# A change to a kernel

A Trainium2 kernel in raw Bass. Each change is traced through the code before it is run; then its result is given, and at the end why.

## The inputs

From the reference program:

~~~python
D_MODEL = 1024
BATCH = 1
SEQ = 512
DEPTH = 1
PLE_DIM = 256
MIX_WIDTH = D_MODEL
ATTN_WIDTH = MIX_WIDTH // 2
SGU_WIDTH = MIX_WIDTH - ATTN_WIDTH
HEAD_DIM = 64
N_ATTN_HEADS = ATTN_WIDTH // HEAD_DIM
N_SGU_GROUPS = 4
SGU_GROUP_DIM = SGU_WIDTH // N_SGU_GROUPS
SGU_CHUNK = 128
DILATION_PAIRS = ((128, 1), (512, 4), (2048, 16))
QBLK = 128
D_FF = ((8 * D_MODEL + 3 * 256 - 1) // (3 * 256)) * 256
PROJ_COLS = 3 * ATTN_WIDTH + 2 * SGU_WIDTH
EPS = 1e-6
NEG = -1e30
DEPTH_2 = 2
N_MIXERS = 2
N_A_LAYERS = (DEPTH_2 + 1) // 2
N_B_LAYERS = DEPTH_2 // 2
Q_BLOCK = 128
SB_HEADS = 16
SB_HEAD_DIM = D_MODEL // SB_HEADS
DSA_HEADS = 16
DSA_LATENT = 128
DSA_V_DIM = D_MODEL // DSA_HEADS
IDX_HEADS = 8
IDX_DIM = 64
TOPK_MAX = 256
DSA_IN = DSA_HEADS * DSA_LATENT + DSA_LATENT + IDX_HEADS * IDX_DIM + IDX_DIM + IDX_HEADS
NUM_BUCKETS = 32
MAX_DISTANCE = 128
FFN_DIM = 2816
CONV_W = 3
RMS_EPS = 1e-6
NEG_2 = -1e30
_drawn_inputs = setup_inputs
def setup_inputs(seed=0):
    out = dict(first_inputs(seed))
    for name, value in second_inputs(seed + 1).items():
        if name != "x":
            out[name + "_2"] = value
    return out
def setup_inputs(seed=0):
    import zlib
    import numpy as np
    out = dict(_drawn_inputs(seed))
    spreads = {}
    factors = {'sgu_ln_g': 3.478,
     'sgu_ln_b': 6.822,
     'b_pe_gate': 8.0,
     'ada_b_2': 6.372,
     'norm_mix_2': 6.356,
     'norm_ffn_2': 4.896,
     'dsa_q_norm_2': 8.0,
     'dsa_k_norm_2': 8.0,
     'rel_bias_2': 5.067,
     'ffn_conv_b_2': 8.0}
    for name, (base, spread) in spreads.items():
        noise = np.random.default_rng([zlib.crc32(name.encode()), seed]).standard_normal(out[name].shape)
        drawn = base * np.exp(spread * noise) if base else spread * noise
        out[name] = __import__('jax').numpy.asarray(drawn.astype(out[name].dtype))
    for name, factor in factors.items():
        out[name] = (out[name] * factor).astype(out[name].dtype)
    return out
~~~

## The kernel

This version passes the check below. Parts that the changes do not touch are left out, as marked.

~~~python
from contextlib import ExitStack
import math
import numpy as np
import concourse.bass as bass
from concourse import mybir
F32 = mybir.dt.float32
F32R = mybir.dt.float32r
BF16 = mybir.dt.bfloat16
U32 = mybir.dt.uint32
ACT = mybir.ActivationFunctionType
ALU = mybir.AluOpType
P = 128
S = 512
D = 1024
DC = D // P
TT = S // P
# ... lines 17 to 20 left out
FC = FF // P
# ... lines 22 to 24 left out
IDX_HEADS, IDX_DIM = 8, 64
TOPK = 128
# ... lines 27 to 30 left out
BLOCK = D
RAW = 4
SPLIT = 4
X_PARTS = 4
MOD = 6 * DC
# ... lines 36 to 39 left out
AHEAD = 2
# ... lines 41 to 44 left out
START, _n = {}, 0
for _name, _count in PHASES:
    START[_name] = _n
# ... lines 48 to 55 left out
for _name, _eng, _count in TILES:
# ... lines 57 to 59 left out
TOKENS_AT = {"z": 0, "bv": 3}
SPLITS = [("pre_mix", 8), ("sgu", 4), ("attn", 4), ("pre_ffn", 8), ("down1", FC), ("p", 2), ("pe_gate", 8), ("mix0", 8),
          ("battn", 8), ("ffn0", 8), ("down2", FC), ("mix1", 8), ("dattn", 8), ("ffn1", 8), ("down3", FC)]
SPLIT_AT, _n = {}, 0
# ... lines 64 to 75 stand in the diff
NORM_CHUNKS = {name: sum(groups) for name, groups in NORM_GROUPS.items()}
SQUARE_AT, GROUP_AT, ADDED_AT, _k, _g = {}, {}, {}, 0, 0
for _name, _groups in NORM_GROUPS.items():
    SQUARE_AT[_name], GROUP_AT[_name], ADDED_AT[_name] = _k, _g, _k - _g
    _k, _g = _k + sum(_groups), _g + len(_groups)
def square_place(name, c):
    before = 0
# ... lines 83 to 91 left out
        ("dsa_q_norm_2", 1), ("dsa_k_norm_2", 1), ("conv", 2 * FC * 8)]
VEC, _n = {}, 0
for _name, _count in VECS:
# ... lines 95 to 101 stand in the diff
    def sb(name, shape, dt=F32, stack=None):
        return (stack or ctx).enter_context(nc.sbuf_tensor(name, shape, dt))
    def sem(name):
        return ctx.enter_context(nc.semaphore(name))
    with ctx:
        x = sb("x", [P, DC, S])
        a_hi = sb("a_hi", [P, DC, S], F32R)
        a_lo = sb("a_lo", [P, DC, S], F32R)
        raw = sb("raw", [P, RAW, BLOCK])
        w_hi = sb("w_hi", [P, SPLIT, BLOCK], F32R)
        w_lo = sb("w_lo", [P, SPLIT, BLOCK], F32R)
        big = sb("big", [P, 24, S])
        tmp = sb("tmp", [P, 4, S])
        with ExitStack() as first:
# ... lines 116 to 124 stand in the diff
        rms = sb("rms", [P, 5, TT])
        first_rstd = sb("first_rstd", [P, TT])
        first_rows = sb("first_rows", [P, S])
        vecs = sb("vecs", [P, N_VECS])
# ... lines 129 to 136 stand in the diff
        ada_part = sb("ada_part", [P, ADA_TURN])
        n_stat = 2 * D_HEADS * TT
        neg_max = sb("neg_max", [P, n_stat])
# ... lines 140 to 162 left out
        bank = [ctx.enter_context(nc.psum_tensor(f"bank{i}", [P, S], F32)) for i in range(6)]
        last_banks = ctx.enter_context(nc.psum_tensor("bank6", [P, 2, S], F32))
        bank += [last_banks[:, i, :] for i in range(2)]
        rstd_bank = bank[5]
# ... lines 167 to 177 stand in the diff
            return vecs[:, VEC[name] + c:VEC[name] + c + n]
        def mod(layer, which, c):
            return mods[:, layer * MOD + which * DC + c:layer * MOD + which * DC + c + 1]
        def f32(ap):
            return ap.bitcast(F32)
        raw_landed = [sem(f"raw_landed{j}") for j in range(RAW)]
        split_begun = sem("split_begun")
        high_ready = sem("high_ready")
        split_ready = sem("split_ready")
        block_done = sem("block_done")
# ... lines 188 to 190 left out
        vecs_landed, consts_landed, bias_landed = sem("vecs_landed"), sem("consts_landed"), sem("bias_landed")
# ... lines 192 to 194 left out
        masks_ready, table_ready = sem("masks_ready"), sem("table_ready")
# ... lines 196 to 199 left out
        rms_ready, inverse_step, rstd_ready = sem("rms_ready"), sem("inverse_step"), sem("rstd_ready")
        scaled_ready, hi_ready, lo_ready, lo_pool_ready = sem("scaled_ready"), sem("hi_ready"), sem("lo_ready"), sem("lo_pool_ready")
# ... lines 202 to 227 left out
        def x_done(name, c):
            if name == "post_mix":
# ... lines 230 to 238 stand in the diff
            pe.wait_ge(banks_free["dve"], 4 + before["dve"])
        def pe_three_passes(pe, o, lhs_hi, lhs_lo, rhs_hi, rhs_lo, start, stop, **kw):
# ... lines 241 to 244 left out
        def pe_tile(pe, name, j, i, first_bank=0, norm=None):
            s = (START[name] + j) % SPLIT
            pe.wait_ge(split_ready, START[name] + 1 + i)
            counter, value = freed(name, i - 3)
            pe.wait_ge(counter, value)
            if name == "k" and j == 3:
                pe.wait_ge(mixed_step, 3)
            for k in range(DC):
                if norm and k == DC - 2:
                    pe_sum_group(pe, norm, 0)
                m = pe_three_passes(pe, bank[(j + first_bank) % 4][:], w_hi[:, s, k * P:(k + 1) * P], w_lo[:, s, k * P:(k + 1) * P],
                                    a_hi[:, k, :], a_lo[:, k, :], k == 0, k == DC - 1)
            m.then_inc(block_done, 1)
        def pe_tile_pair(pe, name, j, chunks, high, low, start=True, stop=True, after=None):
            tiles = [(bank[j + n], (START[name] + j + n) % SPLIT) for n in range(2)]
            for n in range(2):
                pe.wait_ge(split_ready, START[name] + 1 + j + n)
                pe.wait_ge(*freed(name, j + n - 3))
            for k in chunks:
                cols = slice(k * P, (k + 1) * P)
                pe.wait_ge(*high(k))
                for o, s in tiles:
                    pe.matmul(o[:], w_hi[:, s, cols], a_hi[:, k, :], start=start and k == chunks[0], stop=False, skip_group_check=True)
                    pe.matmul(o[:], w_lo[:, s, cols], a_hi[:, k, :], start=False, stop=False, skip_group_check=True)
                pe.wait_ge(*low(k))
                for o, s in tiles:
                    last = stop and k == chunks[-1]
                    m = pe.matmul(o[:], w_hi[:, s, cols], a_lo[:, k, :], start=False, stop=last, skip_group_check=True)
                    if last:
                        m.then_inc(block_done, 1)
                if after is not None:
                    after(k)
        def pe_tiles(pe, name, split=None, norm=None):
# ... lines 278 to 281 left out
            done = 0
            if split == "attn":
# ... lines 284 to 290 left out
                done = 4
            elif split == "pre_ffn":
                pe_tile_pair(pe, name, 0, range(DC), lambda k: (hi_ready, SPLIT_AT[split] + k + 1), lambda k: low_done(split, k),
                             after=lambda k: k and pe_sum_group(pe, split, k - 1))
                pe_sum_group(pe, split, DC - 1)
                pe_tile(pe, name, 2, 2)
# ... lines 297 to 305 stand in the diff
            if (n - done) // 4 > 1:
                with pe.Fori(done // 4, n // 4) as r:
                    for j in range(4):
                        pe_tile(pe, name, j, r * 4 + j)
                done = n // 4 * 4
# ... lines 311 to 314 left out
        def pe_token_tiles(pe, name, halves=1, split=None, between=None):
            if name != "v":
                pe_begin(pe, name)
            for h in range(halves):
                for b in range(4):
# ... lines 320 to 322 left out
                    pe.wait_ge(*((half_ready, 1) if first else (split_ready, START[name] + i + 1)))
# ... lines 324 to 372 left out
        def pe_norm(pe, name, first=0):
# ... lines 374 to 376 left out
        def pe_down(pe, name, n, norm=None):
            def chunk(j, i, start=False):
# ... lines 379 to 382 left out
                for c in (4, 5, 6, 7, 0, 1, 2, 3) if start else range(DC):
                    if start and c == 0:
                        pe_begin(pe, {"down1": "pe_proj", "down2": "qi", "down3": "end"}[name])
                    m = pe_three_passes(pe, bank[c][:], w_hi[:, s, c * P:(c + 1) * P], w_lo[:, s, c * P:(c + 1) * P],
                                        hi, lo, start, False, skip_group_check=True)
# ... lines 388 to 394 left out
            last = range(FC // 4 * 4, FC)
# ... lines 396 to 459 left out
                return a_sems["copied"], u + 1
# ... lines 461 to 466 left out
                          big[half(h), 16 + h // 2, 0:cols], start=True, stop=True).then_inc(a_sems["scores"], 1)
# ... lines 468 to 473 left out
            m.then_inc(a_sems["turned"], 1)
# ... lines 475 to 528 left out
                pe.wait_ge(sems["evac"], h // 2 - 1)
# ... lines 530 to 539 left out
            v.wait_ge(a_sems["scores"], u + 1)
            if u >= A_FIRST:
                v.wait_ge(a_sems["turned"], u - A_FIRST + 1)
# ... lines 543 to 546 left out
            v.wait_ge(a_sems["exp"], u + 1)
# ... lines 548 to 580 left out
                        v.wait_ge(a_sems["turned"], u + 1)
                        v.wait_ge(a_sems["out"], u - 3)
                        v.tensor_copy(y[:, u % 4, 0:cols], a_turned(u)[:, 0:cols]).then_inc(a_sems["copied_fourth"], 1)
        def act_exp(a, u):
            cols = P * (a_units[u][1] + 1)
            a.wait_ge(a_sems["masked"], u + 1)
            a.activation(a_exps(u)[:, 0:cols], a_weights(u)[:, 0:cols], ACT.Exp, bias=neg_max[:, u:u + 1],
                         scale=-1.0, accum_out=den[:, u:u + 1]).then_inc(a_sems["exp"], 1)
        def act_copy(a, u):
            cols = P * (a_units[u][1] + 1)
            a.wait_ge(a_sems["turned"], u + 1)
            if u >= 4:
                a.wait_ge(a_sems["out"], u - 3)
            a.activation(y[:, u % 4, 0:cols], a_turned(u)[:, 0:cols], ACT.Copy).then_inc(a_sems["copied"], 1)
# ... lines 595 to 599 left out
        def act_pairs(a):
            n = len(a_units)
            def evacuate(c):
                a.wait_ge(a_sems["out"], 8 * c + 8)
                a.activation(big[:, c, :], bank[6 + c % 2][:], ACT.Copy).then_inc(a_sems["evac"], 1)
# ... lines 605 to 620 left out
        def pe_attention(pe, sems, units, queries, keys, values, probs, evacuated, ready=()):
# ... lines 622 to 631 left out
                    pe.matmul(score_bank(step)[:, 0:cols], queries(h, i), keys(h, cols), start=True, stop=True).then_inc(sems["scores"], 1)
# ... lines 633 to 637 left out
                        pe.wait_ge(sems["copied"], u - 1)
                    for j in range(i + 1):
                        m = pe.transpose(bank[(3, 5)[u % 2]][:, j * P:(j + 1) * P], tmp[:, u % 4, j * P:(j + 1) * P], ident)
                    m.then_inc(sems["turned"], 1)
# ... lines 642 to 644 left out
                    pe.wait_ge(sems["copied"], u + 1)
# ... lines 646 to 653 left out
        def dve_attention(v, sems, units, tables, base, low, prepared):
            n = len(units)
            for step in range(n + D_LOW):
# ... lines 657 to 662 left out
                    v.wait_ge(sems["scores"], step + 1)
# ... lines 664 to 671 left out
                if 0 <= u < n:
                    h, i = units[u]
                    cols = P * (i + 1)
                    v.wait_ge(sems["exp"], u + 1)
                    v.reciprocal(rden[:, base + u:base + u + 1], den[:, base + u:base + u + 1]).then_inc(sems["rden"], 1)
                    v.wait_ge(sems["rden"], u + 1)
                    if u >= 4:
                        v.wait_ge(sems["turned"], u - 3)
                    v.tensor_scalar(tmp[:, u % 4, 0:cols], score_bank(u)[:, 0:cols], rden[:, base + u:base + u + 1], None,
                                    ALU.mult).then_inc(sems["normed"], 1)
        def act_attention(a, sems, units, probs, base, evacuate):
            n = len(units)
            for step in range(n + D_HIGH):
                if step < n:
# ... lines 686 to 688 left out
                    a.activation(b, b, ACT.Exp, bias=neg_max[:, base + step:base + step + 1],
                                 scale=-1.0, accum_out=den[:, base + step:base + step + 1]).then_inc(sems["exp"], 1)
                u = step - D_COPY
                if 0 <= u < n:
                    cols = P * (units[u][1] + 1)
                    a.wait_ge(sems["turned"], u + 1)
                    if u >= 4:
                        a.wait_ge(sems["out"], u - 3)
                    a.activation(probs(u)[:, 0:cols], bank[(3, 5)[u % 2]][:, 0:cols], ACT.Copy).then_inc(sems["copied"], 1)
                u = step - D_HIGH
# ... lines 699 to 712 stand in the diff
            return bank[(2 + side, 4 + side, 6 + side, 4 + side)[j]], (0, 0, 0, 384)[j]
        def b_logits(u):
            return last_banks[:, :, 0:256] if u == 2 else bank[(4, 5, None, 2, 3)[u]][:]
        def b_unit(t, u):
            return t[:, u, :].rearrange("p (n s) -> p n s", n=2) if u == 2 else t[:, u, :]
        def b_values(h, j):
            return (tmp, probs_t)[h // 8][:, j, 64 * (h % 8):64 * (h % 8) + 64]
        def pe_dense(pe, name, i, b):
            s = (START[name] + i) % SPLIT
            pe.wait_ge(split_ready, START[name] + 1 + i)
            pe.wait_ge(*freed(name, i - 1 if i else -3))
            for k in range(DC):
                m = pe_three_passes(pe, bank[b][:], w_hi[:, s, k * P:(k + 1) * P], w_lo[:, s, k * P:(k + 1) * P],
                                    a_hi[:, k, :], a_lo[:, k, :], k == 0, k == DC - 1)
            m.then_inc(block_done, 1)
        def pe_stick(pe):
# ... lines 729 to 743 stand in the diff
                for side in range(2):
                    mask(side, 1)
# ... lines 746 to 776 stand in the diff
                        u, at = b_place(side, j)
# ... lines 778 to 841 stand in the diff
        def act_stick(a):
            def projection(i):
                if i % 2:
                    act_tile(a, "bqk", B_DENSE[1], START["bqk"] + i, big[:, 16 + i // 2, :])
                else:
                    act_tile(a, "bqk", B_DENSE[0], START["bqk"] + i, big[:, i // 2, :], scale=B_HD ** -0.5)
            def evacuate(c):
                a.wait_ge(b_out, c + 1)
                if c < B_EARLY:
                    a.activation(big[:, c, :], b_out_bank(c)[:], ACT.Copy).then_inc(b_evac, 1)
                else:
                    a.activation(a_hi[:, c, :], b_out_bank(c)[:], ACT.Copy).then_inc(hi_ready, 1)
            def high_of_early(k):
# ... lines 855 to 883 stand in the diff
        def act_squares(a, name, srcs, waits):
            for c, src in enumerate(srcs):
# ... lines 886 to 919 left out
        def dve_diag(v, name, add=True, wait=True):
# ... lines 921 to 947 left out
        def write_low(e, sem_done, split, c, shift=None, first=0):
# ... lines 949 to 954 left out
        def dve_scale_split(v, name, split, chunks, srcs, gain, shift=None, first=0):
# ... lines 956 to 963 left out
        def act_high(a, name, chunks, shift=None, first=0):
# ... lines 965 to 1012 left out
        def _(sp):
            sp.dma_start(vec("ln_pre_mix", 0, DC), vecs_in[:, VEC["ln_pre_mix"]:VEC["ln_pre_mix"] + DC]).then_inc(gain_landed, 16)
            for j in range(X_PARTS):
                part = slice(j * DC // X_PARTS, (j + 1) * DC // X_PARTS)
# ... lines 1017 to 1033 left out
        def _(pool):
            def split(j, s, b, turn, wait=True, pieces=1):
                pool.wait_ge(raw_landed[j], turn * 16 + 16)
                if wait:
                    pool.wait_ge(block_done, b - (SPLIT - 1))
                pool.sem_inc(split_begun, 1)
                pool.tensor_scalar(w_hi[:, s, :], raw[:, j, :], 1.0, 1.0, ALU.mult, ALU.mult).then_inc(high_ready, 1)
                pool.wait_ge(high_ready, b + 1)
                for n in range(pieces):
                    part = slice(n * (BLOCK // pieces), (n + 1) * (BLOCK // pieces))
                    m = pool.tensor_tensor(w_lo[:, s, part], raw[:, j, part], f32(w_hi[:, s, part]), ALU.subtract)
                m.then_inc(split_ready, 1)
# ... lines 1046 to 1048 left out
            def split_stream(first, end):
                turns = (end - first) // RAW
                if turns:
                    with pool.Fori(0, turns) as r:
                        for j in range(first, first + RAW):
                            split(j % RAW, j % SPLIT, r * RAW + j, r + j // RAW)
                for b in range(first + turns * RAW, end):
                    split(b % RAW, b % SPLIT, b, b // RAW)
            pool.wait_ge(raw_landed[0], 16)
            pool.sem_inc(split_begun, 1)
            for n, (high, low) in enumerate(((half_high, half_ready), (high_ready, split_ready))):
                part = slice(n * S, (n + 1) * S)
                pool.tensor_scalar(w_hi[:, 0, part], raw[:, 0, part], 1.0, 1.0, ALU.mult, ALU.mult).then_inc(high, 1)
                pool.wait_ge(high, 1)
                pool.tensor_tensor(w_lo[:, 0, part], raw[:, 0, part], f32(w_hi[:, 0, part]), ALU.subtract).then_inc(low, 1)
            for b in range(1, SPLIT):
                split(b, b, b, 0, wait=False)
            split_stream(SPLIT, START["gu1"] + AHEAD)
            for c in X_POOL:
                add_post(pool, 0, c, x_pool_ready)
            for b in range(START["gu1"] + AHEAD, START["gu1"] + SPLIT):
# ... lines 1070 to 1087 stand in the diff
            begun = START["qi"] + AHEAD
            for g in range(3):
                ahead = START["dq"] + (11, 15, 17)[g]
                split_stream(begun, ahead)
# ... lines 1092 to 1099 left out
            for n, (h, i) in enumerate(masked_units):
                cols = P * (i + 1)
                if n >= 4:
                    pool.wait_ge(d_sems["masked"], d_units.index(masked_units[n - 4]) + 1)
                pool.tensor_tensor(table_buf(n)[:, 0:cols], d_table(h, cols), not_selected[:, i, 0:cols], ALU.add).then_inc(table_ready, 1)
# ... lines 1105 to 1110 left out
        def _(pe):
# ... lines 1112 to 1116 left out
            pe.wait_ge(masks_ready, 1)
# ... lines 1118 to 1127 left out
            for g in range(GROUPS):
# ... lines 1129 to 1131 left out
                    pe.wait_ge(mixed_step, 1)
                for i in range(TT):
                    m = pe.matmul(bank[(4, 5, 3, 4)[g]][:, i * P:(i + 1) * P], big[:, 16 + i, g * P:(g + 1) * P], ws[:, g, :],
# ... lines 1135 to 1141 stand in the diff
            pe_pairs(pe)
            pe_tiles(pe, "out1", "attn", norm="post_mix")
            pe_norm(pe, "post_mix", 1)
# ... lines 1145 to 1151 left out
            pe.wait_ge(*low_done("p", 1))
            for b in range(2):
                s = (START["pe_proj"] + b) % SPLIT
                pe.wait_ge(split_ready, START["pe_proj"] + b + 1)
                for t in range(4):
# ... lines 1157 to 1161 left out
                    m.then_inc(*((pe_ready, 1) if t < 3 else (block_done, 1)))
# ... lines 1163 to 1166 left out
            pe_token_tiles(pe, "bv", 2, "mix0")
            pe_stick(pe)
            pe_tiles(pe, "out2", "battn", norm="ffn0")
            pe_norm(pe, "ffn0", 1)
            pe_tiles(pe, "gu2", "ffn0")
# ... lines 1172 to 1276 left out
            def turn(r, split=False):
                for jj in range(2):
                    a.wait_ge(hidden_ready, layer * FC + jj + 1 + 2 * r)
                    for g in range(2):
                        n = 2 * jj + g
                        col = VEC["conv"] + (layer * FC + jj) * 8 + 4 * g
                        a.wait_ge(block_done, START[phase] + n + 1 + 4 * r)
                        a.activation(tmp[:, n, :], bank[n][:], ACT.Identity, bias=vecs[:, bass.ds(r * 16 + (col + 3), 1)],
                                     scale=vecs[:, bass.ds(r * 16 + (col + 2), 1)]).then_inc(conv_base, 1)
                    counter, value = freed(phase, 2 * jj + 1)
                    a.wait_ge(counter, value + 4 * r)
                    a.activation(tmp[:, 2 * jj, :], tmp[:, 2 * jj, :], ACT.Silu).then_inc(silu_ready, 1)
                    if split and jj == 0:
                        act_split_first_hidden(a, "down2" if layer == 0 else "down3")
# ... lines 1291 to 1305 left out
        def _(a):
# ... lines 1307 to 1413 left out
            def high_of_residual(c):
                a.wait_ge(*x_done("post_ffn", c))
                a.activation(a_hi[:, c, :], x[:, c, :], ACT.Copy).then_inc(high_rounded, 1)
                if c >= 2:
                    a.wait_ge(lo_ready, LOW_AT["pe_gate"] + c - 1)
                a.wait_ge(high_rounded, c + 1)
                a.activation(high_bank(c), f32(a_hi[:, c, :]), ACT.Copy).then_inc(hi_ready, 1)
# ... lines 1421 to 1434 left out
            act_rms(a, "mix0")
            a.wait_ge(mods_ready, 1)
            act_high(a, "mix0", DC, shift=lambda c: mod(0, 0, c))
            for h in range(2):
# ... lines 1439 to 1445 stand in the diff
            act_x_squares(a, "ffn0", "out2")
            act_rms(a, "ffn0")
            act_high(a, "ffn0", DC, shift=lambda c: mod(0, 3, c))
# ... lines 1449 to 1455 left out
            a.wait_ge(block_done, START["ki"] + 1)
            a.activation(tmp[0:64, 2, :], bank[0][0:64, :], ACT.Copy)
            a.activation(index_rows, bank[0][IDX_DIM:IDX_DIM + IDX_HEADS, :], ACT.Copy).then_inc(wi_rows, 1)
            a.activation(tmp[64:P, 3, :], bank[0][0:64, :], ACT.Copy).then_inc(banks_free["act"], 1)
# ... lines 1460 to 1493 left out
            a.activation(wi[:].rearrange("p t h -> p (t h)"), bank[4][:, 0:TT * IDX_HEADS], ACT.Copy,
                         scale=IDX_HEADS ** -0.5).then_inc(wi_taken, 1)
# ... lines 1496 to 1551 left out
        def dve_conv(v, layer):
            phase = "gu2" if layer == 0 else "gu3"
            def turn(r, split=False):
                for jj in range(2):
                    for g in range(2):
                        n = 2 * jj + g
                        col = VEC["conv"] + (layer * FC + jj) * 8 + 4 * g
                        v.wait_ge(conv_base, layer * 2 * FC + n + 1 + 4 * r)
                        v.scalar_tensor_tensor(tmp[:, n, 1:S], bank[n][:, 0:S - 1], vecs[:, bass.ds(r * 16 + (col + 1), 1)],
                                               tmp[:, n, 1:S], ALU.mult, ALU.add).then_inc(conv_step, 1)
                        v.wait_ge(conv_step, layer * 2 * FC + n + 1 + 4 * r)
                        v.scalar_tensor_tensor(tmp[:, n, 2:S], bank[n][:, 0:S - 2], vecs[:, bass.ds(r * 16 + col, 1)],
                                               tmp[:, n, 2:S], ALU.mult, ALU.add).then_inc(banks_free["dve"], 1)
                    counter, value = freed(phase, 2 * jj + 2)
                    v.wait_ge(counter, value + 4 * r)
                    v.wait_ge(silu_ready, FC + layer * FC + jj + 1 + 2 * r)
                    v.tensor_tensor(big[:, bass.ds(r * 2 + jj, 1), :].rearrange("p o s -> p (o s)"), tmp[:, 2 * jj, :],
                                    tmp[:, 2 * jj + 1, :], ALU.mult).then_inc(hidden_ready, 1)
                    if split and jj == 0:
                        dve_split_first_hidden(v, "down2" if layer == 0 else "down3")
# ... lines 1572 to 1574 left out
        def dve_residual(v, update, layer, which, ready, n, norm=None):
# ... lines 1576 to 1587 left out
        def _(v):
# ... lines 1589 to 1601 left out
            def scaled_tile(name, c, dst, factor):
                v.wait_ge(block_done, START[name] + c + 1)
                v.scalar_tensor_tensor(dst, bank[c][:], factor, first_rows[:], ALU.mult, ALU.mult).then_inc(banks_free["dve"], 1)
# ... lines 1605 to 1609 left out
            v.tensor_tensor(ws[:], ws[:], upper.unsqueeze(1).broadcast_to([P, GROUPS, P]), ALU.mult).then_inc(ws_masked, 1)
# ... lines 1611 to 1620 left out
            v.tensor_scalar(z_rstd[:], z_mv[:, :, 1], EPS, None, ALU.add).then_inc(z_step, 16)
            v.wait_ge(z_step, 32)
# ... lines 1623 to 1630 stand in the diff
                if n in (6, 14):
                    gate_tile(2 + n // 14)
                t, g = n // 4, n % 4
                zg = big[:, 16 + t, g * P:(g + 1) * P]
                v.tensor_scalar(zg, zg, z_mv[:, n, 0:1], z_rstd[:, n:n + 1], ALU.subtract, ALU.mult).then_inc(z_normed, 1)
            for t in range(TT):
                zt = big[:, 16 + t, :].rearrange("p (g i) -> p g i", g=GROUPS)
                v.wait_ge(z_normed, 16 + 4 * t + 4)
                v.tensor_tensor(zt, zt, sgu_g[:].unsqueeze(1).broadcast_to([P, GROUPS, P]), ALU.mult).then_inc(z_step, 1)
            for t in range(TT):
                zt = big[:, 16 + t, :].rearrange("p (g i) -> p g i", g=GROUPS)
                v.wait_ge(z_step, 33 + t + 1)
                v.tensor_tensor(zt, zt, sgu_b[:].unsqueeze(1).broadcast_to([P, GROUPS, P]), ALU.add).then_inc(z_normed, 1)
# ... lines 1644 to 1751 left out
            for n in range(4):
                layer, which = n // 2, (1, 4)[n % 2]
                name = ("norm_mix_2", "norm_ffn_2")[n % 2]
                at = layer * MOD + which * DC
# ... lines 1756 to 1797 left out
            def top_round(n):
                i, turn = 1 + n // (TOPK // 8), n % (TOPK // 8)
                cols = P * (i + 1)
                scores = big[:, 20 + i, 0:cols]
# ... lines 1802 to 1834 left out
            for t in range(2, TT):
                v.wait_ge(*freed("dq", 4 * 3 + t + 1))
                for h in range(4):
                    n = 4 * TT * 3 + 4 * t + h
                    q = q_tokens(3, t)[:, h * P:(h + 1) * P]
                    v.tensor_tensor_reduce(tmp[:, 2 + t % 2, h * P:(h + 1) * P], q, q, 1.0, 0.0, ALU.mult, ALU.add, q_sums[:, n:n + 1]).then_inc(q_summed, 1)
# ... lines 1841 to 1849 left out
            dve_attention(v, d_sems, d_units, d_table, n_stat // 2, prepared=prepared,
                          low=lambda v, c: dve_low_of_bank(v, "dattn", c, bank[6 + c % 2]))
            dve_residual(v, "out3", 1, 2, lambda c: v.wait_ge(block_done, START["out3"] + c + 1), 4, "ffn1")
            dve_diag(v, "ffn1", add=False)
            dve_scale_split(v, "ffn1", "ffn1", DC, lambda c: x[:, c, :], lambda c: gains[:, 3, c:c + 1], lambda c: mod(1, 3, c))
            dve_conv(v, 1)
            dve_split_hidden(v, "down3")
            dve_residual(v, "down3", 1, 5, lambda c: wait_down(v, 2, c), 8)
# ... lines 1858 to 1865 stand in the diff
    p, m = np.arange(P)[:, None], np.arange(S)[None, :]
    dist = p - (m - (S - P))
# ... lines 1868 to 1905 left out
        "bqk": np.stack([tile_blocks(sb_in[:, 0:D]), tile_blocks(sb_in[:, D:2 * D])], axis=1).reshape(-1, P, BLOCK), "bv": token_blocks(sb_in[:, 2 * D:3 * D]),
        "out2": tile_blocks(a["sb_w_out_2"][0]),
# ... lines 1908 to 1913 left out
    return np.concatenate([parts[name] for name, _ in PHASES], axis=0)
# ... lines 1915 to 1919 left out
    return np.concatenate(parts, axis=1)
# ... lines 1921 to 1932 left out
        "consts": constant_tiles(),
# ... lines 1934 to 1951 left out
~~~

## The check

Each version is built for the chip and then run in the instruction-level simulator with its race detector on. The run must end, and the outputs must be finite and agree with the reference within bounds. A version can fail by a data race, a semaphore race, a deadlock, NaN or inf, wrong values, a read of memory that it has not written, or a refusal by the build. The simulator fills memory that was never written with NaN and refuses most reads of bytes that still belong to an earlier tile.

## Change 1, to the kernel above

~~~diff
--- before.py
+++ after.py
@@ -64,12 +64,15 @@
 for _name, _count in SPLITS:
     SPLIT_AT[_name] = _n
     _n += _count
-POOL_LOWS = ["mix0", "ffn0", "mix1", "ffn1"]
-POOL_AT = {name: DC // 2 * n for n, name in enumerate(POOL_LOWS)}
+POOL_LOWS = {"mix0": (1, 3, 5, 7), "battn": (1, 3, 5), "ffn0": (1, 3, 5, 7), "mix1": (1, 3, 5, 7), "ffn1": (1, 3, 5, 7)}
+POOL_AT, _n = {}, 0
+for _name, _chunks in POOL_LOWS.items():
+    POOL_AT[_name] = _n
+    _n += len(_chunks)
 LOW_AT, _n = {}, 0
 for _name, _count in SPLITS:
     LOW_AT[_name] = _n
-    _n += _count // 2 if _name in POOL_LOWS else _count
+    _n += _count - len(POOL_LOWS.get(_name, ()))
 NORM_GROUPS = {"pre_mix": (8,), "sgu": (4,), "attn": (4,), "post_mix": (7, 1), "pre_ffn": (1,) * 8,
                "post_ffn": (2, 2, 2, 1, 1), "mix0": (7, 1), "ffn0": (7, 1), "mix1": (2, 2, 2, 1, 1), "ffn1": (7, 1)}
 NORM_INDEX = {name: n for n, name in enumerate(NORM_GROUPS)}
@@ -95,7 +98,7 @@
     VEC[_name] = _n
     _n += _count
 N_VECS = _n
-CONSTS = ["ident", "ones", "neg_ones", "neg_suffix", "upper", "causal", "strict"]
+CONSTS = ["ident", "ones", "upper", "causal", "strict"]
 def two_blocks(nc, x_in, p_in, vecs_in, stream_in, ada_in, consts_in, bias_in, onehot_in, rel_in,
                sgu_g_in, sgu_b_in, bs_in, ws_in, c_in, scratch, out):
     ctx = ExitStack()
@@ -116,9 +119,7 @@
             y = sb("y", [P, DC, S], F32, first)
             bias = sb("bias", [P, DC, S], F32, first)
         with ExitStack() as second:
-            soft = sb("soft", [P, 6, S], F32, second)
-            sp_hi = sb("sp_hi", [P, 5, S], F32R, second)
-            sp_lo = sb("sp_lo", [P, 5, S], F32R, second)
+            soft = sb("soft", [P, 5, S], F32, second)
             ctx.push(second.pop_all())
         squares = sb("squares", [P, 2, S])
         square_sum = sb("square_sum", [P, 2, S])
@@ -129,8 +130,6 @@
         consts = sb("consts", [P, len(CONSTS), P])
         ident_b = sb("ident_b", [P, P], BF16)
         strict_b = sb("strict_b", [P, P], BF16)
-        neg_ones_r = sb("neg_ones_r", [P, P], F32R)
-        neg_suffix_r = sb("neg_suffix_r", [P, P], F32R)
         mods = sb("mods", [P, 2 * MOD])
         gains = sb("gains", [P, 4, DC])
         kq_gain = sb("kq_gain", [P, 1])
@@ -167,11 +166,9 @@
         cond_bank = last_banks[:].rearrange("p n s -> p (n s)")
         ident = consts[:, 0, :]
         ones = consts[:, 1, :]
-        neg_ones = consts[:, 2, :]
-        neg_suffix = consts[:, 3, :]
-        upper = consts[:, 4, :]
-        causal = consts[:, 5, :]
-        strict = consts[:, 6, :]
+        upper = consts[:, 2, :]
+        causal = consts[:, 3, :]
+        strict = consts[:, 4, :]
         q_rms = squares[:, 0, 0:5 * D_HEADS * TT].rearrange("p (k n) -> p k n", k=5)
         gate_rstd = squares[:, 0, :]
         def vec(name, c, n=1):
@@ -230,9 +227,10 @@
                 return (x_pool_ready, X_POOL.index(c) + 1) if c in X_POOL else (x_ready, 1 + sum(k not in X_POOL for k in range(c)))
             return x_ready, X_AT[name] + c + 1
         def low_done(name, c):
-            if name not in POOL_LOWS:
-                return lo_ready, LOW_AT[name] + c + 1
-            return (lo_pool_ready, POOL_AT[name] + c // 2 + 1) if c % 2 else (lo_ready, LOW_AT[name] + c // 2 + 1)
+            mine = POOL_LOWS.get(name, ())
+            if c in mine:
+                return lo_pool_ready, POOL_AT[name] + mine.index(c) + 1
+            return lo_ready, LOW_AT[name] + sum(k not in mine for k in range(c)) + 1
         def pe_begin(pe, name):
             before = FREED[name][1]
             pe.wait_ge(banks_free["act"], 4 + before["act"])
@@ -297,9 +295,13 @@
                 pe_spread(pe, split)
                 pe_tile(pe, name, 3, 3)
                 done = 4
+            elif split == "battn":
+                pe_tile_pair(pe, name, 0, range(B_EARLY + 1, DC), lambda k: (hi_ready, SPLIT_AT[split] + k + 1), lambda k: low_done(split, k), start=False)
+                pe_early(pe, 2, range(B_EARLY + 1, DC))
+                pe_tile(pe, name, 3, 3)
+                done = 4
             elif split is not None:
-                pe_tile_pair(pe, name, 0, range(B_EARLY + 1 if split == "battn" else 0, DC), lambda k: (hi_ready, SPLIT_AT[split] + k + 1), lambda k: low_done(split, k),
-                             start=split != "battn")
+                pe_tile_pair(pe, name, 0, range(DC), lambda k: (hi_ready, SPLIT_AT[split] + k + 1), lambda k: low_done(split, k))
                 for j in range(2, 4):
                     pe_tile(pe, name, j, j)
                 done = 4
@@ -699,14 +701,14 @@
                 if u >= 0 and units[u][0] % 2 and units[u][1] == TT - 1:
                     a.wait_ge(sems["out"], u + 1)
                     evacuate(a, units[u][0] // 2)
-        b_z, b_neg, b_exp, b_ln, b_sp, b_hi, b_lo, b_e, b_a, b_out, b_evac = (
-            sem(f"b_{k}") for k in ("scores", "neg_abs", "exp", "ln", "softplus", "high", "low", "logits", "weights", "out", "evac"))
+        b_z, b_take, b_keep, b_left, b_weights, b_turned, b_copied_act, b_copied_dve, b_out, b_evac = (
+            sem(f"b_{k}") for k in ("scores", "take", "keep", "left", "weights", "turned", "copied_act", "copied_dve", "out", "evac"))
         y_flat = y[:].rearrange("p c s -> p (c s)")
         B_PAIRS, B_UNITS = B_HEADS // 2, 5
         B_DENSE, B_WEIGHTS = (0, 1), 8
         B_EARLY = 6
         def b_out_bank(c):
-            return bank[1 if c < B_PAIRS - 1 else 2]
+            return bank[1 if c < B_PAIRS - 1 else 6]
         def b_place(side, j):
             return ((3 + side, 0), (side, 0), (2, 256 * side), (side, 384))[j]
         def b_bank(side, j):
@@ -729,15 +731,18 @@
             def logits(c, side, j, first):
                 o, at = b_bank(side, j)
                 rows = slice(64 * side, 64 * side + 64)
-                pe.matmul(o[:, at:at + S - P * j], big[rows, 16 + c, j * P:(j + 1) * P], big[rows, c, j * P:S],
+                i = TT - 1 - j
+                pe.matmul(o[:, at:at + S - P * j], big[rows, c, i * P:(i + 1) * P], big[rows, 16 + c, 0:S - P * j],
                           start=first, stop=True, skip_group_check=True)
             def mask(side, j):
                 o, at = b_bank(side, j)
-                return pe.matmul(o[:, at:at + P], ident_b[:], strict_b[:], start=False, stop=True, skip_group_check=True)
-            def logits_of_later_keys(c):
+                own = at + P * (TT - 1 - j)
+                return pe.matmul(o[:, own:own + P], strict_b[:], ident_b[:], start=False, stop=True, skip_group_check=True)
+            def logits_of_early_queries(c):
                 pe.wait_ge(*freed("bqk", 2 * c + 2))
                 if c:
-                    pe.wait_ge(b_a, B_UNITS * (c - 1) + 3)
+                    pe.wait_ge(b_copied_act, 3 * (c - 1) + 2)
+                    pe.wait_ge(b_copied_dve, 2 * (c - 1) + 1)
                 for j in (1, 3, 2):
                     for side in range(2):
                         logits(c, side, j, j != 3)
@@ -746,31 +751,29 @@
                     mask(side, 3).then_inc(b_z, 1)
                 mask(0, 2)
                 mask(1, 2).then_inc(b_z, 1)
-            def logits_of_first_keys(c):
-                if c:
-                    pe.wait_ge(b_a, B_UNITS * c)
+            def copied(c):
+                pe.wait_ge(b_copied_act, 3 * c)
+                pe.wait_ge(b_copied_dve, 2 * c)
+            def logits_of_last_queries(c):
+                copied(c)
                 logits(c, 0, 0, True)
                 logits(c, 1, 0, True)
                 for side in range(2):
                     mask(side, 0).then_inc(b_z, 1)
-            def suffixes(c):
+            def turn(c):
+                pe.wait_ge(b_weights, B_UNITS * (c + 1))
                 for u in range(B_UNITS):
-                    pe.wait_ge(b_lo, B_UNITS * c + max(u + 1, 3))
                     for side in range(2):
                         for j in range(TT):
                             if b_place(side, j)[0] != u:
                                 continue
                             o, at = b_bank(side, j)
-                            for j2 in range(j, TT):
-                                u2, at2 = b_place(side, j2)
-                                w = S - P * j2
-                                first = at + P * (j2 - j)
-                                for part in (sp_hi, sp_lo):
-                                    m = pe.matmul(o[:, first:first + w], (neg_suffix_r if j2 == j else neg_ones_r)[:],
-                                                  part[:, u2, at2:at2 + w], start=False, stop=True, skip_group_check=True)
-                    m.then_inc(b_e, 1)
+                            for i in range(j, TT):
+                                own, first = b_place(side, TT - 1 - i)
+                                m = pe.transpose(o[:, at + P * (i - j):at + P * (i - j + 1)], soft[:, own, first + P * j:first + P * (j + 1)], ident)
+                    m.then_inc(b_turned, 1)
             def outputs(c):
-                pe.wait_ge(b_a, B_UNITS * (c + 1))
+                copied(c + 1)
                 pe.wait_ge(*freed("bqk", 2 * min(c + 2, B_PAIRS)))
                 for j in range(TT):
                     for side in range(2):
@@ -778,64 +781,76 @@
                         m = pe.matmul(b_out_bank(c)[64 * side:64 * side + 64, P * j:S], b_values(2 * c + side, j),
                                       big[:, B_WEIGHTS + u, at:at + S - P * j], start=j == 0, stop=j == TT - 1)
                 m.then_inc(b_out, 1)
-            def pe_early(pe, j, chunks):
-                pe.wait_ge(split_ready, START["out2"] + 1 + j)
-                s = (START["out2"] + j) % SPLIT
-                for k in chunks:
-                    cols = slice(k * P, (k + 1) * P)
-                    pe.wait_ge(hi_ready, SPLIT_AT["battn"] + k + 1)
-                    pe.matmul(bank[j][:], w_hi[:, s, cols], a_hi[:, k, :], start=k == 0, stop=False, skip_group_check=True)
-                    pe.matmul(bank[j][:], w_lo[:, s, cols], a_hi[:, k, :], start=False, stop=False, skip_group_check=True)
-                    pe.wait_ge(*low_done("battn", k))
-                    pe.matmul(bank[j][:], w_hi[:, s, cols], a_lo[:, k, :], start=False, stop=False, skip_group_check=True)
             for n in range(2):
                 pe_dense(pe, "bqk", n, B_DENSE[n])
-            logits_of_later_keys(0)
-            logits_of_first_keys(0)
+            logits_of_early_queries(0)
+            logits_of_last_queries(0)
+            for c in range(B_PAIRS - 1):
+                for n in range(2):
+                    if n and c:
+                        pe.wait_ge(b_evac, c)
+                    pe_dense(pe, "bqk", 2 * (c + 1) + n, B_DENSE[n])
+                turn(c)
+                logits_of_early_queries(c + 1)
+                outputs(c)
+                logits_of_last_queries(c + 1)
+            pe_begin(pe, "out2")
+            pe_early(pe, 0, range(B_EARLY))
+            pe.wait_ge(*low_done("battn", B_EARLY))
+            pe_early(pe, 1, range(B_EARLY))
+            turn(B_PAIRS - 1)
+            for j in range(2):
+                pe_early(pe, j, range(B_EARLY, B_EARLY + 1))
+            outputs(B_PAIRS - 1)
+            pe_early(pe, 2, range(B_EARLY + 1))
+        def pe_early(pe, j, chunks):
+            pe.wait_ge(split_ready, START["out2"] + 1 + j)
+            s = (START["out2"] + j) % SPLIT
+            for k in chunks:
+                cols = slice(k * P, (k + 1) * P)
+                last = k == DC - 1
+                pe.wait_ge(hi_ready, SPLIT_AT["battn"] + k + 1)
+                pe.matmul(bank[j][:], w_hi[:, s, cols], a_hi[:, k, :], start=k == 0, stop=False, skip_group_check=True)
+                pe.matmul(bank[j][:], w_lo[:, s, cols], a_hi[:, k, :], start=False, stop=False, skip_group_check=True)
+                pe.wait_ge(*low_done("battn", k))
+                m = pe.matmul(bank[j][:], w_hi[:, s, cols], a_lo[:, k, :], start=False, stop=last, skip_group_check=True)
+                if last:
+                    m.then_inc(block_done, 1)
+        def dve_stick(v):
+            def left(c, u):
+                v.wait_ge(b_keep, B_UNITS * c + u + 1)
+                for side in range(2):
+                    for j in range(TT):
+                        if b_place(side, j)[0] == u:
+                            o, at = b_bank(side, j)
+                            width = S - P * j
+                            keys = o[:, at:at + width][:, ::-1]
+                            m = v.tensor_tensor_scan(keys, keys, ones[:, 0:1].broadcast_to([P, width]), 1.0, ALU.mult, ALU.mult)
+                m.then_inc(b_left, 1)
+            def weights(c, u):
+                t, z = b_unit(soft, u), b_logits(u)
+                n = t.shape[-1] - 1
+                v.wait_ge(b_left, B_UNITS * c + u + 1)
+                v.tensor_tensor(t[..., 0:n], t[..., 0:n], z[..., 1:n + 1], ALU.mult).then_inc(b_weights, 1)
             for c in range(B_PAIRS):
-                if c < B_PAIRS - 1:
-                    for n in range(2):
-                        if n and c:
-                            pe.wait_ge(b_evac, c)
-                        pe_dense(pe, "bqk", 2 * (c + 1) + n, B_DENSE[n])
-                else:
-                    pe_begin(pe, "out2")
-                    pe_early(pe, 0, range(B_EARLY))
-                    pe.wait_ge(*low_done("battn", B_EARLY))
-                    pe_early(pe, 1, range(B_EARLY + 1))
-                    pe_early(pe, 0, range(B_EARLY, B_EARLY + 1))
-                suffixes(c)
-                if c < B_PAIRS - 1:
-                    logits_of_later_keys(c + 1)
-                outputs(c)
-                if c < B_PAIRS - 1:
-                    logits_of_first_keys(c + 1)
-        def dve_stick(v):
-            def negative(c, u):
-                v.wait_ge(b_z, B_UNITS * c + u + 1)
-                if c:
-                    v.wait_ge(b_lo, B_UNITS * (c - 1) + u + 1)
-                v.tensor_scalar(b_unit(soft, u).bitcast(U32), b_logits(u).bitcast(U32), 0x80000000, None,
-                                ALU.bitwise_or).then_inc(b_neg, 1)
-            def softplus(c, u):
-                v.wait_ge(b_ln, B_UNITS * c + u + 1)
-                v.scalar_tensor_tensor(b_unit(soft, u), b_logits(u), 0.0, b_unit(soft, u), ALU.max, ALU.add).then_inc(b_sp, 1)
-                if c and u == 0:
-                    v.wait_ge(b_e, B_UNITS * c)
-                v.wait_ge(b_sp, B_UNITS * c + u + 1)
-                v.tensor_copy(sp_hi[:, u, :], soft[:, u, :]).then_inc(b_hi, 1)
-            for c in range(B_PAIRS):
-                for u in range(B_UNITS):
-                    negative(c, u)
                 if c == B_PAIRS - 1:
                     dve_low_of_bank(v, "battn", c - 1, b_out_bank(c - 1))
                 for u in range(B_UNITS):
-                    softplus(c, u)
+                    left(c, u)
+                    if u:
+                        weights(c, u - 1)
+                weights(c, B_UNITS - 1)
+                for u in (1, 3):
+                    v.wait_ge(b_turned, B_UNITS * c + u + 1)
+                    v.tensor_copy(b_unit(big[:, B_WEIGHTS:B_WEIGHTS + B_UNITS, :], u), b_logits(u)).then_inc(b_copied_dve, 1)
                 if c == B_PAIRS - 2:
                     for k in range(B_EARLY):
-                        v.wait_ge(hi_ready, SPLIT_AT["battn"] + k + 1)
-                        v.tensor_tensor(a_lo[:, k, :], big[:, k, :], f32(a_hi[:, k, :]), ALU.subtract).then_inc(lo_ready, 1)
+                        if k not in POOL_LOWS["battn"]:
+                            low_of_early(v, lo_ready, k)
             dve_low_of_bank(v, "battn", B_PAIRS - 1, b_out_bank(B_PAIRS - 1))
+        def low_of_early(e, sem_done, k):
+            e.wait_ge(hi_ready, SPLIT_AT["battn"] + k + 1)
+            e.tensor_tensor(a_lo[:, k, :], big[:, k, :], f32(a_hi[:, k, :]), ALU.subtract).then_inc(sem_done, 1)
         def dve_low_of_bank(v, name, c, b):
             v.wait_ge(hi_ready, SPLIT_AT[name] + c + 1)
             v.tensor_tensor(a_lo[:, c, :], b[:], f32(a_hi[:, c, :]), ALU.subtract).then_inc(lo_ready, 1)
@@ -855,29 +870,40 @@
                 a.wait_ge(block_done, START["bqk"] + 2 * B_PAIRS)
                 a.wait_ge(b_evac, k + 1)
                 a.activation(a_hi[:, k, :], big[:, k, :], ACT.Copy).then_inc(hi_ready, 1)
+            def take(c, u):
+                a.wait_ge(b_z, B_UNITS * c + u + 1)
+                a.activation(b_unit(soft, u), b_logits(u), ACT.Sigmoid).then_inc(b_take, 1)
+            def keep(c, u):
+                a.wait_ge(b_take, B_UNITS * c + u + 1)
+                a.activation(b_logits(u), b_logits(u), ACT.Sigmoid, scale=-1.0).then_inc(b_keep, 1)
+            def copy(c, u):
+                a.wait_ge(b_turned, B_UNITS * c + u + 1)
+                a.activation(b_unit(big[:, B_WEIGHTS:B_WEIGHTS + B_UNITS, :], u), b_logits(u), ACT.Copy).then_inc(b_copied_act, 1)
             for i in range(2):
                 projection(i)
             for c in range(B_PAIRS):
-                for u in range(B_UNITS):
-                    if c and u == 3:
-                        evacuate(c - 1)
-                    a.wait_ge(b_neg, B_UNITS * c + u + 1)
-                    a.activation(soft[:, u, :], soft[:, u, :], ACT.Exp).then_inc(b_exp, 1)
-                for u in range(B_UNITS):
-                    a.wait_ge(b_exp, B_UNITS * c + u + 1)
-                    a.activation(soft[:, u, :], soft[:, u, :], ACT.Ln, bias=1.0).then_inc(b_ln, 1)
+                if c == B_PAIRS - 1:
+                    evacuate(c - 1)
+                take(c, 0)
+                take(c, 1)
+                keep(c, 0)
+                take(c, 2)
+                keep(c, 1)
+                keep(c, 2)
+                if 0 < c < B_PAIRS - 1:
+                    evacuate(c - 1)
+                take(c, 3)
+                take(c, 4)
+                keep(c, 3)
+                keep(c, 4)
                 if c < B_PAIRS - 1:
                     for n in range(2):
                         projection(2 * (c + 1) + n)
-                for u in range(B_UNITS):
-                    if c == B_PAIRS - 2:
-                        high_of_early(u)
-                    a.wait_ge(b_e, B_UNITS * c + u + 1)
-                    if c and u == 0:
-                        a.wait_ge(b_out, c)
-                    a.activation(b_unit(big[:, B_WEIGHTS:B_WEIGHTS + B_UNITS, :], u), b_logits(u), ACT.Exp).then_inc(b_a, 1)
+                for u in (0, 2, 4):
+                    copy(c, u)
                 if c == B_PAIRS - 2:
-                    high_of_early(B_EARLY - 1)
+                    for k in range(B_EARLY):
+                        high_of_early(k)
             evacuate(B_PAIRS - 1)
         def square_buf(name, added):
             return bank[6 + added % 2][:] if name == "pre_mix" else squares[:, added % 2, :]
@@ -1070,18 +1096,10 @@
                 split(b % RAW, b % SPLIT, b, b // RAW, pieces=4)
             split_stream(START["gu1"] + SPLIT, START["bv"] + AHEAD)
             pool_lows("mix0")
-            split_stream(START["bv"] + AHEAD, START["bqk"] + 6)
-            for c in range(B_PAIRS):
-                for u in range(B_UNITS):
-                    pool.wait_ge(b_hi, B_UNITS * c + u + 1)
-                    if c and u == 0:
-                        pool.wait_ge(b_e, B_UNITS * c)
-                    pool.tensor_tensor(sp_lo[:, u, :], soft[:, u, :], f32(sp_hi[:, u, :]), ALU.subtract).then_inc(b_lo, 1)
-                if c == B_PAIRS - 2:
-                    pool.wait_ge(*low_done("battn", B_EARLY - 1))
-                for b in range(START["bqk"] + 2 * c + 6, START["bqk"] + 2 * c + 8):
-                    split(b % RAW, b % SPLIT, b, b // RAW)
-            split_stream(START["out2"] + SPLIT + 2, START["gu2"] + AHEAD)
+            split_stream(START["bv"] + AHEAD, START["out2"] + SPLIT)
+            for k in POOL_LOWS["battn"]:
+                low_of_early(pool, lo_pool_ready, k)
+            split_stream(START["out2"] + SPLIT, START["gu2"] + AHEAD)
             pool_lows("ffn0")
             split_stream(START["gu2"] + AHEAD, START["qi"] + AHEAD)
             pool_lows("mix1")
@@ -1135,7 +1153,7 @@
                                   start=True, stop=True)
                 m.then_inc(mixed_ready, 1)
             pe_tiles(pe, "k")
-            pe.wait_ge(masks_ready, 5)
+            pe.wait_ge(masks_ready, 3)
             pe.wait_ge(mixed_step, 4)
             pe_sum_group(pe, "sgu", 0)
             pe_token_tiles(pe, "v", between=pe_first_units)
@@ -1439,7 +1457,7 @@
                 for t in range(TT):
                     act_token_tile(a, "bv", h, t, (tmp, probs_t)[h][:, t, :])
             act_stick(a)
-            a.wait_ge(b_e, B_UNITS * B_PAIRS)
+            a.wait_ge(b_turned, B_UNITS * B_PAIRS)
             for n, dst in enumerate((y, bias)):
                 src = bass.AP(tensor=scratch.tensor, offset=8 * n * SPAN, ap=[[1, P], [SPAN, 8], [1, S]])
                 a.dma_start(dst[:], src).then_inc(tables_landed, 16)
@@ -1623,8 +1641,6 @@
             v.reciprocal(z_rstd[:], z_rstd[:]).then_inc(z_step, 1)
             v.tensor_copy(ident_b[:], ident).then_inc(masks_ready, 1)
             v.tensor_copy(strict_b[:], strict).then_inc(masks_ready, 1)
-            v.tensor_copy(neg_ones_r[:], neg_ones).then_inc(masks_ready, 1)
-            v.tensor_copy(neg_suffix_r[:], neg_suffix).then_inc(masks_ready, 1)
             v.wait_ge(z_std, 1)
             gate_tile(1)
             for n in range(16):
@@ -1858,8 +1874,7 @@
 def constant_tiles():
     i = np.arange(P)
     row, col = i[:, None], i[None, :]
-    tiles = {"ident": row == col, "ones": np.ones((P, P)), "neg_ones": -np.ones((P, P)),
-             "neg_suffix": np.where(row >= col, -1.0, 0.0), "upper": col >= row,
+    tiles = {"ident": row == col, "ones": np.ones((P, P)), "upper": col >= row,
              "causal": np.where(col > row, NEG, 0.0), "strict": np.where(row >= col, NEG, 0.0)}
     return np.stack([np.asarray(tiles[n], np.float32) for n in CONSTS], axis=1)
 def first_bias():
~~~

### Trace

1. Hunks, in order.
- `POOL_LOWS` becomes a dict. "battn" gives chunks 1, 3, 5 to Pool. `LOW_AT` and `POOL_AT` are recounted.
- `CONSTS` drops `neg_ones` and `neg_suffix`. The indices of `upper`, `causal` and `strict` become 2, 3, 4.
- SBUF: `soft` goes from 6 to 5 rows. `sp_hi`, `sp_lo`, `neg_ones_r` and `neg_suffix_r` are removed.
- `low_done` and the "battn" branch of `pe_tiles`: banks 0 to 3, `hi_ready`, `lo_ready`, `lo_pool_ready`, `block_done`.
- New semaphores. `b_out_bank(7)` moves from bank 2 to bank 6.
- PE: logits now have queries on partitions; the mask operands swap; `turn` transposes `soft` into banks 2 to 7; `pe_early` moves out and gains `last`.
- DVE: reversed scans in PSUM, `weights`, two copies. ACT: sigmoids, three copies, evacuations.
- Pool: one split stream to `out2 + SPLIT`, then three lows.
- `masks_ready` 5 becomes 3; the table DMA waits on `b_turned`; `constant_tiles` is cut.

2. Low counts. "battn" has 8 - 3 = 5 DVE lows. Chunk 6 waits for base + 4 (0, 2, 4, 6) and chunk 7 for base + 5. DVE produces 0, 2, 4 at c=6, then 6, then 7, which matches. Pool produces 1, 3, 5 and `mine.index(c) + 1` gives 1, 2, 3. The other names keep four each. Closed.

3. Constants. Only `ident_b` and `strict_b` increments leave with the two deleted copies, so 5 - 2 = 3 agrees. The new order in `CONSTS` is ident, ones, upper, causal, strict, indices 0 to 4. Closed.

4. Arithmetic of the stick. Place j holds query block i = 3 - j with keys 0 to 128(i+1). For j=1, side 0: bank 4, columns 0:384, own block at 256. The mask is `strict_b` transposed, so a key at or above the query gets NEG. `keep` is sigmoid(-z), 1 where masked. The reversed scan leaves the product over keys k and later; `weights` multiplies take[k] by left[k+1]. Does index 383 pick up column 384 of j=3? Yes, but take there is sigmoid(-1e30) = 0 and the factor is finite. The last column is not multiplied, and is masked in every row. Scans and `weights` each read one PSUM tensor plus one SBUF tensor, which the Trainium skill's PSUM page permits (at most one PSUM tensor input), and they write 4-byte fp32.

5. Transposes. For side 0, key block 1 and query block 3: source place j=0, unit 3, columns 128:256; destination bank 4 at 256. `turn` waits `b_weights` 5(c+1), so no DVE read of those banks is open. Closed.

6. Reuse of banks. Before pair c=1, `logits_of_early_queries` waits `b_copied_act` 2 (units 0, 2) and `b_copied_dve` 1 (unit 1), covering banks 4 to 7. The last queries wait 3 and 2, covering banks 2 and 3. Middle trip c=3: 3·2+2 = 8 and 2·2+1 = 5, the same units. `outputs(7)` writes bank 6 after `copied(8)` = 24 and 16. `pe_early(pe, 2, ...)` takes bank 2 after that. `pe_early(pe, 1, ...)` takes bank 1 after `low_done("battn", 6)`, when ACT and DVE have both read it. Closed.

7. Is `big[:, 8+u]` overwritten while `outputs(c-1)` reads it, now that the `b_out` wait is gone? PE issues `outputs(c-1)` before `turn(c)`, and matmuls complete in program order by the Trainium skill's PSUM page, so `b_turned` covers it. `soft` is likewise reused only after `b_z` of the next pair, behind `turn`.

8. Deadlock. In c=6, dense 15 waits `b_evac` 6, given by ACT's `evacuate(5)` after `keep(6, 2)`. That needs `outputs(5)`, which PE issued in trip 5. Pool's last split before the lows needs `block_done` START["out2"], reached by dense 15. The lows then need `high_of_early`, which needs the same count. The tail gives `block_done` for tiles 0 and 1, then 2, then 3. No cycle.

9. SBUF layout, the remaining hunk. `y` and `bias` are entered in `first`, inside `with ExitStack() as first:`. Each is 8·512·4 = 16384 bytes per partition, together 32768. `with ExitStack() as second:` stands one level further out, after `first` has closed, so its tensors take the bytes `y` and `bias` gave back.
Before the change: 6·2048 + 5·2048 + 5·2048 = 32768 bytes, exactly the same span. Everything entered afterwards began beyond `bias`.
After the change: `soft` is 5·2048 = 10240 bytes and nothing else is in `second`.

10. What lands in bytes 10240 to 32768 of that span? `squares`, entered next, is 4096 bytes: 10240 to 14336, rows 5 and 6 of `y`. `square_sum` is 4096: 14336 to 18432, row 7 of `y` and row 0 of `bias`. `rms` is 80 bytes, `first_rstd` 16, `first_rows` 2048, so `vecs` starts near 20.6 KB. Its "conv" columns alone are 2·22·8·4 = 1408 bytes. `consts` (2560 bytes) follows it at close distance, still inside `bias`, as do `mods` and `gains`, allowing for small alignment.

11. Might the allocator not reuse freed bytes? The table load says otherwise: `a.wait_ge(b_e, ...)`, now `b_turned`, stands before DMAs into `y` and `bias`, a wait needed because the stick's buffers share those bytes. The removed sixth row of `soft` served as padding to the full 32768.

12. Is the overlap live at once? The first columns of `vecs` are loaded at the start by `sp.dma_start(vec("ln_pre_mix", ...))`, and `vecs` is read through both layers, down to the "conv" columns. `bias` also has its own arrival semaphore, `bias_landed`, apart from `vecs_landed` and `consts_landed`; the issuing lines are left out. Separate transfers into shared bytes are not ordered by their queues, per the Trainium skill's DMA page, and no printed wait orders these names against each other. Later, the two table DMAs fill all of `y` and `bias` after only `b_turned`. They write over `square_sum` and the second layer's vectors, while PE, ACT and DVE go on with out2 and its norm. That clash is printed in full: `ones` in `consts`, `vecs` and `squares` are used after it with no wait on `tables_landed`.

13. Weighing. The stick itself holds together. The shrunken `second` stack puts permanent tensors over `y` and `bias` on every schedule. Wrong values would follow too, but overlapping unordered accesses are met first, at the initial loads or in the first layer. The forecast is a data race in SBUF, with wrong values as the lesser alternative.

Verdict before the run: it fails with a data race (chance of passing: 5 in 100).

### Result

The version failed with a data race.

~~~text
RaceCondition: Single-core race (core 0)
WRITE(bias) without proper synchronization with prior op READ(rms) which is DVE instruction #19, but this WRITE is only synchronized with DVE instructions through #18. The current op is SDMA packets on HWDGE queue of Activation (qActDynamicHW) engines 0,1,2,3,4,5,6,7,8,9,10,11,12,13,14,15 (#7 on engine 0).
Prior Instruction I-9303 : DVE Reciprocal wait:S[rms_ready]>=1 out=[dt.float32@rms_set+8:[[20, 128], [1, 4]]] in=[dt.float32@rms_set:[[20, 128], [1, 4]]]  update:S[inverse_step]++1
Current Instruction I-7187 : ACT DMACopy out=[dt.float32@bias_set:[[4096, 128], [1, 4096]]] in=[dt.float32@in_bias_set:[[4096, 128], [1, 4096]]] queue=qActDynamicHW mode=Copy oob_is_err=True cce_op=AluOpType.bypass single_packet=False ant_dge_precooked=True  update:S[bias_landed]+=16
~~~

## Trying a fix

Steps 9 and 10 found this. The message's `rms` lies at bytes 18432 to 18512 of the shared span, inside `bias`, so I-7187's load meets DVE reciprocal I-9303. The 16-row `y` and `bias` span must be reserved in full by `second`, which fixes every later tensor at once.

~~~diff
--- before.py
+++ after.py
@@ -120,5 +120,5 @@
             bias = sb("bias", [P, DC, S], F32, first)
         with ExitStack() as second:
-            soft = sb("soft", [P, 5, S], F32, second)
+            soft = sb("soft", [P, 2 * DC, S], F32, second)
             ctx.push(second.pop_all())
         squares = sb("squares", [P, 2, S])
~~~

`soft` now takes 16 x 2048 = 32768 bytes, as the old `soft`, `sp_hi` and `sp_lo` did, so `squares` and all later tensors start beyond `bias`. The total is below the version that passed, since two F32R tensors and two constants are gone. Only rows 0 to 4 are accessed, and the wait for `b_turned` covers them before the table loads. The main risk is a second fault in the new stick, which the run had not reached. Chance of passing: 80 in 100.

The patched version passed the check.

The run confirms that with 32768 bytes reserved the race is gone, and that no second fault shows in the rewritten stick; the patched version was not run on a chip. The patch cures the overlap and adds no wait. It gives up 22528 bytes, rows 5 to 15 of `soft`, which the printed lines leave unused. It takes back no other line of the change, and the printed lines show no second place to mend.

## Why change 1 failed

The rule that decides the case is the code's own allocation order: tensors such as `squares`, `rms` and `vecs`, entered after `second`, live for the whole kernel, so `second` has to hold at least as many bytes as `first` did, unless the accesses of every tensor that reaches into the span are ordered against those of `y` and `bias` and neither side writes over contents that the other still needs. Before the change 12288 + 10240 + 10240 = 32768 bytes did so exactly, and that total, not a wait, kept the later tensors apart from `y` and `bias`.

A chip could be harmed: by the message nothing holds the DMA back until the Reciprocal has read, so it can land first and corrupt what the Reciprocal reads. Any resulting value error was not run.

The trace in hindsight. The fault was found before the run, and steps 9 and 10 decided it. Step 3 names the wrong increments: those of `neg_ones_r` and `neg_suffix_r` leave, while those of `ident_b` and `strict_b` stay; its count of 3 holds. Step 12 goes too far in "That clash is printed in full". Many lines after the table DMAs are left out, so an absent wait on `tables_landed` cannot be read from the print. The overlap of bytes there is certain; its unordered use is only likely, and was not run.

Step 12 also rested on left-out lines for the first loads, and step 11 on an inference about reuse. The message settles the reuse and shows the first load of `bias` unordered against `rms`; it does not speak of `vecs` or `consts`. The patched version lacks the clash of the table DMAs with these tensors, since nothing entered after `second` stays in the span. Its pass also agrees with steps 2 to 8 on the stick, as far as the simulator goes.

To carry over. When an edit shrinks or removes buffers in a scope that reuses a closed scope's bytes, and longer-lived tensors are allocated after it, add up both scopes: if the second is smaller, later tensors overlap the first one's buffers, and waits written for separate memory need not cover that.
